# A change to a kernel

A Trainium2 kernel in Tile. Each change is traced through the code before it is run; then its result is given, and at the end why.

## The inputs

From the reference program:

~~~python
D_MODEL = 1024
BATCH = 1
SEQ = 256
DEPTH = 4
N_MIXERS = 3
MEM_LEN = 256
EPS = 1e-6
DA_HEADS = 8
DA_QK_DIM = 64
DA_V_DIM = 2 * DA_QK_DIM
Q_BLOCK = 128
REL_BUCKETS = 32
REL_MAX_DIST = 128
HG_EXPAND = 128
HG_HEADS = D_MODEL // HG_EXPAND
HG_V_DIM = D_MODEL // HG_HEADS
HG_CHUNK = 64
SG_CHUNK = 128
SG_GROUPS = 8
SG_WIDTH = D_MODEL
SG_GROUP_DIM = SG_WIDTH // SG_GROUPS
CA_HEADS = 4
CA_HEAD_DIM = D_MODEL // CA_HEADS
D_FF = int(math.ceil(8 * D_MODEL / 3 / 256)) * 256
N_A = (DEPTH + 2) // 3
N_B = (DEPTH + 1) // 3
N_C = DEPTH // 3
kernel_name = "hybrid_diffattn_hgrn2_gmlp_trunk"
_drawn_inputs = setup_inputs
def setup_inputs(seed: int = 0) -> dict:
    key = jax.random.key(seed)
    k = jax.random.split(key, 32)
    f32 = jnp.float32
    def nrm(kk, shape, scale):
        return jax.random.normal(kk, shape, f32) * scale
    def gain(kk, shape):
        return 1.0 + nrm(kk, shape, 0.02)
    D = D_MODEL
    return {
        "x": nrm(k[0], (BATCH, SEQ, D), 1.0),
        "mem": nrm(k[1], (BATCH, MEM_LEN, D), 1.0),
        "rel_bias": nrm(k[2], (DA_HEADS, REL_BUCKETS), 0.5),
        "norm_mix": gain(k[3], (DEPTH, D)),
        "norm_cross": gain(k[4], (DEPTH, D)),
        "norm_ffn": gain(k[5], (DEPTH, D)),
        "norm_mem": gain(k[6], (D,)),
        "norm_final": gain(k[7], (D,)),
        "da_w_in": nrm(k[8], (N_A, D, 3 * D), D ** -0.5),
        "da_w_out": nrm(k[9], (N_A, D, D), D ** -0.5),
        "da_lq1": nrm(k[10], (N_A, DA_QK_DIM), 0.1),
        "da_lk1": nrm(k[11], (N_A, DA_QK_DIM), 0.1),
        "da_lq2": nrm(k[12], (N_A, DA_QK_DIM), 0.1),
        "da_lk2": nrm(k[13], (N_A, DA_QK_DIM), 0.1),
        "da_subln": gain(k[14], (N_A, DA_V_DIM)),
        "hg_w_in": nrm(k[15], (N_B, D, 4 * D), D ** -0.5),
        "hg_w_out": nrm(k[16], (N_B, D, D), D ** -0.5),
        "hg_lower_bounds": nrm(k[17], (DEPTH, HG_HEADS * HG_EXPAND), 0.5),
        "hg_onorm": gain(k[18], (N_B, HG_V_DIM)),
        "sg_w_in": nrm(k[19], (N_C, D, 2 * SG_WIDTH), D ** -0.5),
        "sg_w_out": nrm(k[20], (N_C, SG_WIDTH, D), SG_WIDTH ** -0.5),
        "sg_vnorm": gain(k[21], (N_C, SG_WIDTH)),
        "sg_w_s": nrm(k[22], (N_C, SG_GROUPS, SG_CHUNK, SG_CHUNK), SG_CHUNK ** -0.5),
        "sg_b_s": 1.0 + nrm(k[23], (N_C, SG_GROUPS, SG_CHUNK), 0.1),
        "ca_w_q": nrm(k[24], (DEPTH, D, D), D ** -0.5),
        "ca_w_kv": nrm(k[25], (DEPTH, D, 2 * D), D ** -0.5),
        "ca_w_o": nrm(k[26], (DEPTH, D, D), D ** -0.5),
        "ffn_w_gu": nrm(k[27], (DEPTH, D, 2 * D_FF), D ** -0.5),
        "ffn_w_down": nrm(k[28], (DEPTH, D_FF, D), D_FF ** -0.5),
    }
def setup_inputs(seed=0):
    import zlib
    import numpy as np
    out = dict(_drawn_inputs(seed))
    spreads = {}
    factors = {'norm_cross': 8.0,
     'norm_mem': 8.0,
     'norm_final': 2.861,
     'da_subln': 2.945,
     'hg_lower_bounds': 4.333,
     'hg_onorm': 6.032,
     'sg_vnorm': 8.0}
    for name, (base, spread) in spreads.items():
        noise = np.random.default_rng([zlib.crc32(name.encode()), seed]).standard_normal(out[name].shape)
        drawn = base * np.exp(spread * noise) if base else spread * noise
        out[name] = __import__('jax').numpy.asarray(drawn.astype(out[name].dtype))
    for name, factor in factors.items():
        out[name] = (out[name] * factor).astype(out[name].dtype)
    return out
~~~

## The kernel

This version passes the check below. Parts that the changes do not touch are left out, as marked.

~~~python
import math
from contextlib import ExitStack
import numpy as np
import concourse.bass as bass
import concourse.tile as tile
from concourse import mybir
from concourse._compat import with_exitstack
F32 = mybir.dt.float32
F32R = mybir.dt.float32r
U8 = mybir.dt.uint8
AF = mybir.ActivationFunctionType
ALU = mybir.AluOpType
AX = mybir.AxisListType
P = 128
D = 1024
S = 256
DEPTH = 4
# ... lines 18 to 21 left out
N_RAW, N_SPL = 3, 3
# ... lines 23 to 33 left out
    runs, lo = [], 0
# ... lines 35 to 39 left out
def level_masks():
# ... lines 41 to 43 left out
    for e in range(7):
        half = 1 << e
        out.append((s // (2 * half) == t // (2 * half)) & ((s // half) % 2 == 0) & ((t // half) % 2 == 1))
    return np.ascontiguousarray(np.stack(out, 1).astype(np.float32))
class Trunk:
    def __init__(self, ctx, tc, a, out):
        self.tc, self.nc, self.a, self.out = tc, tc.nc, a, out
        pool = lambda name, **kw: ctx.enter_context(tc.tile_pool(name=name, **kw))
        self.pc = pool("const", bufs=1)
# ... lines 53 to 60 stand in the diff
        self.plan = []
    def slab(self, i, shape, dt=F32, name=None):
        return self.pslab.tile(shape, dt, tag=f"S{i}", name=name)
    def small(self, shape, name, dt=F32, bufs=None):
        return self.psm.tile(shape, dt, name=name, tag=name, bufs=bufs)
    def ps(self, name="ps"):
        return self.pps.tile([P, 512], F32, tag="ps", name=name)
    def plan_block(self, w, cols, nk):
        self.plan.append(len(self.units))
        for u in range(nk // 2):
            self.units.append((w, cols, u))
    def load_to(self, n):
        nc = self.nc
        while self.n_load < min(n, len(self.units)):
            w, cols, u = self.units[self.n_load]
            width = sum(c for _, c in cols)
            r = self.pw.tile([P, 2, width], F32, tag="raw", bufs=N_RAW, name="wraw")
            o = 0
            for c0, cw in cols:
                nc.sync.dma_start(
                    out=r[:, :, o : o + cw],
                    in_=w[u * 256 : (u + 1) * 256, c0 : c0 + cw].rearrange("(k p) n -> p k n", p=P),
                )
                o += cw
            self.raw[self.n_load] = r
            self.n_load += 1
# ... lines 87 to 104 left out
    def block(self, xh, xl, nk, mode, done, width=1024):
# ... lines 106 to 113 left out
        acc = {}
        def mm(key, k, kk, wh, wl, parts):
            first, last = k == 0, k == nk - 1
            if key not in acc:
                acc[key] = self.pacc.tile([P, 512], F32, tag="acc", name="acc")
# ... lines 119 to 159 left out
    def act_split(self, hi, lo, src, g=None):
        nc = self.nc
        if g is None:
            nc.scalar.copy(hi, src)
            nc.vector.tensor_tensor(lo, src, hi.bitcast(F32), op=ALU.subtract)
        else:
            nc.scalar.activation(hi, src, AF.Copy, scale=g)
            nc.vector.scalar_tensor_tensor(lo, src, g, hi.bitcast(F32), op0=ALU.mult, op1=ALU.subtract)
    def transpose_split(self, src, hi, lo, chunks, gain):
        nc = self.nc
        for c in range(0, len(chunks), 2):
            ps = self.ps("pst")
            two = chunks[c : c + 2]
            for i, (cs, _) in enumerate(two):
                for t in range(2):
                    nc.tensor.transpose(
                        ps[:, i * 256 + t * P : i * 256 + (t + 1) * P], src[:, t, cs * P : (cs + 1) * P], self.ident
                    )
            if gain is None:
                c0 = two[0][1]
                n = len(two)
                self.act_split(
# ... lines 182 to 184 left out
            else:
                for i, (_, cd) in enumerate(two):
                    self.act_split(hi[:, cd, :], lo[:, cd, :], ps[:, i * 256 : (i + 1) * 256], gain(cd))
    def power(self, out, ss, n):
        nc = self.nc
        nc.vector.tensor_scalar(out, ss, 1.0 / n, EPS, op0=ALU.mult, op1=ALU.add)
        nc.gpsimd.tensor_tensor(out, out, self.mhalf[:, : out.shape[1]], op=ALU.pow)
    def sumsq(self, acc, src):
        junk = self.small([P, 512], "junk", bufs=1)
# ... lines 194 to 206 stand in the diff
        nc, a, tc = self.nc, self.a, self.tc
# ... lines 208 to 220 stand in the diff
        nc.scalar.dma_start(out=g2[16:18, :], in_=a["da_subln"])
        nc.scalar.dma_start(out=g2[18:19, :], in_=a["hg_onorm"])
        self.ones = self.pc.tile([P, P], F32, name="ones")
# ... lines 224 to 226 left out
        self.masks = self.pc.tile([P, 8, P], U8, name="masks")
        mf = self.slab(7, [P, 8, P], name="masksf")
        nc.scalar.dma_start(out=mf, in_=a["c_masks"])
        nc.gpsimd.tensor_copy(self.masks, mf)
        self.G = self.pc.tile([P, P + 19], F32, name="G")
        ps = self.ps("psg")
        nc.tensor.transpose(ps[:, :P], g1, self.ident)
        nc.tensor.transpose(ps[:, P : P + 19], g2, self.ident[:19, :19])
# ... lines 235 to 244 left out
        m = self.small([P, 8], "lbm", bufs=1)
        nc.vector.tensor_reduce(m, lbr.rearrange("p l c -> p c l"), axis=AX.X, op=ALU.max)
        e = self.small([P, 4, 8], "lbe", bufs=1)
        nc.vector.tensor_tensor(e, lbr, m.unsqueeze(1).to_broadcast([P, 4, 8]), op=ALU.subtract)
        nc.scalar.activation(e, e, AF.Exp)
        z = self.small([P, 8], "lbz", bufs=1)
        nc.vector.tensor_reduce(z, e.rearrange("p l c -> p c l"), axis=AX.X, op=ALU.add)
        nc.vector.reciprocal(z, z)
        sm = self.small([P, 2, 8], "lbs", bufs=1)
        nc.vector.tensor_tensor(sm, e[:, 0:2, :], z.unsqueeze(1).to_broadcast([P, 2, 8]), op=ALU.mult)
        self.lb = self.pc.tile([P, 2, 8], F32, name="lb")
# ... lines 256 to 265 stand in the diff
        nc.vector.tensor_reduce(ls, pr.rearrange("p a l d -> p (a l) d"), axis=AX.X, op=ALU.add)
        nc.scalar.activation(ls, ls, AF.Exp)
        self.lam = self.pc.tile([P, 2], F32, name="lam")
        self.gsub = self.pc.tile([P, 2], F32, name="gsub")
        nc.vector.tensor_tensor(self.lam, ls[:, 0:2], ls[:, 2:4], op=ALU.subtract)
        for j in range(2):
            li = 0.8 - 0.6 * math.exp(-0.3 * (3 * j))
            nc.vector.tensor_scalar_add(self.lam[:, j : j + 1], self.lam[:, j : j + 1], li)
# ... lines 274 to 280 stand in the diff
            nc.gpsimd.tensor_copy(tb[:, 255 - hi : 256 - lo], rel[:, b : b + 1].to_broadcast([8, n]))
        self.tbd = self.pd.tile([8, 384], F32, name="tbd")
# ... lines 283 to 288 stand in the diff
                self.sumsq(ss[:, t, n : n + 1], self.mem[:, t, n * 512 : (n + 1) * 512])
        st = self.small([P, 2], "sst", bufs=2)
        nc.vector.tensor_reduce(st, ss, axis=AX.X, op=ALU.add)
        r = self.small([P, 2], "rstd", bufs=2)
        self.power(r, st, D)
        for t in range(2):
            nc.vector.tensor_scalar_mul(self.mem[:, t], self.mem[:, t], r[:, t : t + 1])
        self.mh = self.slab(0, [P, 8, 256], F32R, name="mh")
        self.ml = self.slab(1, [P, 8, 256], F32R, name="ml")
        self.transpose_split(self.mem, self.mh, self.ml, [(c, c) for c in range(8)], self.g_mem)
    def begin_norm(self, pair, gain):
        self.xh = self.slab(pair, [P, 8, 256], F32R, name="xh")
        self.xl = self.slab(pair + 1, [P, 8, 256], F32R, name="xl")
        self.xss = self.small([P, 2, 2], "ss", bufs=2)
        self.xgain = gain
    def norm_half(self, n):
        for t in range(2):
            self.sumsq(self.xss[:, t, n : n + 1], self.x[:, t, n * 512 : (n + 1) * 512])
        self.transpose_split(self.x, self.xh, self.xl, [(c, c) for c in range(4 * n, 4 * n + 4)], self.xgain)
        if n == 1:
            st = self.small([P, 2], "sst", bufs=2)
            self.nc.vector.tensor_reduce(st, self.xss, axis=AX.X, op=ALU.add)
            self.rstd = self.small([P, 2], "rstd", bufs=2)
            self.power(self.rstd, st, D)
    def into_x(self, pair, gain):
# ... lines 314 to 316 left out
        def done(t, n, ps):
            xs = self.x[:, t, n * 512 : (n + 1) * 512]
            nc.vector.tensor_tensor(xs, ps, xs, op=ALU.add)
            if t == 1:
                if gain is not None:
# ... lines 322 to 325 left out
    def final_half(self, n):
        nc = self.nc
        if n == 0:
            self.xss = self.small([P, 2, 2], "ss", bufs=2)
        for t in range(2):
            self.sumsq(self.xss[:, t, n : n + 1], self.x[:, t, n * 512 : (n + 1) * 512])
        if n == 1:
            st = self.small([P, 2], "sst", bufs=2)
            nc.vector.tensor_reduce(st, self.xss, axis=AX.X, op=ALU.add)
            r = self.small([P, 2], "rstd", bufs=2)
            self.power(r, st, D)
            y = self.slab(9, [P, 2, D], name="y")
            for t in range(2):
                for n in range(2):
                    c = slice(n * 512, (n + 1) * 512)
                    nc.vector.scalar_tensor_tensor(
                        y[:, t, c], self.x[:, t, c], r[:, t : t + 1], self.gfin[:, c], op0=ALU.mult, op1=ALU.mult
                    )
                    nc.sync.dma_start(
                        out=self.out[0].rearrange("(t p) d -> p t d", p=P)[:, t, c], in_=y[:, t, c]
                    )
# ... lines 347 to 374 stand in the diff
        xh, xl = self.chunks(self.xh), self.chunks(self.xl)
        rstd = self.rstd
        def done_k(b, ps):
            nc.vector.tensor_tensor(
                kt[:, 2 * b : 2 * b + 2, :], ps.rearrange("p (c t) -> p c t", c=2),
                self.rb.unsqueeze(1).to_broadcast([P, 2, 256]), op=ALU.mult,
            )
        def done_q(b, ps):
# ... lines 383 to 443 stand in the diff
        nc = self.nc
# ... lines 445 to 451 stand in the diff
            nc.tensor.matmul(ps, lhsT=flip, rhs=rev[:, h : h + 2, :], start=True, stop=True)
# ... lines 453 to 470 stand in the diff
                    c = slice((hp * 2 + h) * P, (hp * 2 + h + 1) * P)
                    nc.vector.scalar_tensor_tensor(
                        ov[:, h, t, :], pv[:, h, t, :], r[:, i : i + 1], times[:, t, c], op0=ALU.mult, op1=ALU.mult
                    )
        self.transpose_split(o, oh, ol, [(2 * hp, 2 * hp), (2 * hp + 1, 2 * hp + 1)], lambda c: gain)
    def hgrn2(self, l, fill):
        nc = self.nc
        rstd = self.rstd
        xh, xl = self.chunks(self.xh), self.chunks(self.xl)
        q = self.slab(9, [P, 8, 256], name="hq")
        f = self.slab(10, [P, 8, 256], name="hf")
# ... lines 482 to 488 stand in the diff
        def done_g(t, n, ps):
            nc.scalar.activation(g[:, t, n * 512 : (n + 1) * 512], ps, AF.Silu, scale=rstd[:, t : t + 1])
        def done_f(b, ps):
            fs = f[:, 2 * b : 2 * b + 2, :]
            nc.vector.tensor_tensor(
                fs, ps.rearrange("p (c t) -> p c t", c=2), self.rb.unsqueeze(1).to_broadcast([P, 2, 256]), op=ALU.mult
            )
            nc.scalar.activation(fs, fs, AF.Sigmoid)
            for c in (2 * b, 2 * b + 1):
                nc.vector.tensor_scalar(
                    f[:, c, :], f[:, c, :], self.lb[:, 1, c : c + 1], self.lb[:, 0, c : c + 1], op0=ALU.mult, op1=ALU.add
                )
            nc.vector.tensor_scalar(kk[:, 2 * b : 2 * b + 2, :], fs, -1.0, 1.0, op0=ALU.mult, op1=ALU.add)
        def done_q(b, ps):
            qs = q[:, 2 * b : 2 * b + 2, :]
            nc.vector.tensor_tensor(
# ... lines 505 to 556 stand in the diff
            pso = self.ps("pso")
            for i in range(2):
                h = 2 * hp + i
                oo = i * 256
                hv = slice(h * P, (h + 1) * P)
                nc.tensor.matmul(pso[:, oo : oo + P], lhsT=A[:, 0, h, :], rhs=v[:, 0, hv], start=True, stop=True)
                nc.tensor.matmul(pso[:, oo + P : oo + 256], lhsT=A01[:, h, :], rhs=v[:, 0, hv], start=True, stop=False)
                nc.tensor.matmul(pso[:, oo + P : oo + 256], lhsT=A[:, 1, h, :], rhs=v[:, 1, hv], start=False, stop=True)
            if hp == 0:
                oh = self.slab(10, [P, 8, 256], F32R, name="oh")
                ol = self.slab(11, [P, 8, 256], F32R, name="ol")
            self.heads_out(o, pso, hp, oh, ol, self.g_on, g)
        fill()
        self.block(self.chunks(oh), self.chunks(ol), 8, "A", self.into_x(5, self.g_cross(l)))
    def sgu(self, l, fill):
        nc, a = self.nc, self.a
        rstd = self.rstd
        xh, xl = self.chunks(self.xh), self.chunks(self.xl)
        u = self.slab(9, [P, 8, 256], name="su")
        v = self.slab(10, [P, 2, D], name="sv")
# ... lines 577 to 582 left out
        nc.gpsimd.affine_select(
            out=w, in_=w, compare_op=ALU.is_ge, fill=0.0, base=0, pattern=[[0, 8], [-1, P]], channel_multiplier=1
        )
        for hq in range(2):
            ps = self.ps("psw")
            for i in range(4):
                nc.tensor.transpose(ps[:, i * P : (i + 1) * P], w[:, hq * 4 + i, :], self.ident)
            nc.scalar.copy(wT[:, hq * 4 : hq * 4 + 4, :], ps.rearrange("p (g t) -> p g t", g=4))
        ss = self.small([P, 2, 2], "vss", bufs=1)
        def done_v(t, n, ps):
            vs = v[:, t, n * 512 : (n + 1) * 512]
# ... lines 594 to 604 stand in the diff
        rv = self.small([P, 2], "vr", bufs=1)
        self.power(rv, st, D)
# ... lines 607 to 615 stand in the diff
                gi = 2 * gp + i
                for t in range(2):
# ... lines 618 to 621 left out
                nc.vector.scalar_tensor_tensor(
                    y[:, gi, :].rearrange("p (t s) -> p t s", t=2),
                    ps[:, i * 256 : (i + 1) * 256].rearrange("p (t s) -> p t s", t=2),
                    self.g_v(gi),
# ... lines 626 to 660 stand in the diff
            nc.vector.tensor_tensor(mx, mx, nsc, op=ALU.mult)
            for t in range(2):
                nc.scalar.activation(
                    e[:, t, :], ps[:, t * 256 : (t + 1) * 256], AF.Exp,
                    bias=mx[:, t : t + 1], scale=sc[:, t : t + 1], accum_out=sm[:, t : t + 1],
                )
            nc.vector.reciprocal(sm, sm)
            for t in range(2):
                nc.vector.tensor_scalar_mul(e[:, t, :], e[:, t, :], sm[:, t : t + 1])
            pst = self.ps("pse")
            for m in range(2):
                for t in range(2):
# ... lines 673 to 689 stand in the diff
        nc = self.nc
        rstd = self.rstd
# ... lines 692 to 694 left out
        xh, xl = self.chunks(self.xh), self.chunks(self.xl)
        c0 = 0
        for bi, w in enumerate(self.FFN_COLS):
            h = tmp[:, bi % 2]
            def done(t, n, ps):
                hs = h[:, t, :w]
                if n == 0:
                    nc.scalar.activation(hs, ps[:, :w], AF.Silu, scale=rstd[:, t : t + 1])
                else:
                    nc.vector.scalar_tensor_tensor(hs, ps[:, :w], rstd[:, t : t + 1], hs, op0=ALU.mult, op1=ALU.mult)
            self.block(xh, xl, 8, "A", done, width=2 * w)
# ... lines 706 to 712 left out
        last = l == DEPTH - 1
        if last:
            self.gfin = self.pslab.tile([P, D], F32, tag="S2", name="gfin")
            nc.scalar.dma_start(out=self.gfin, in_=self.a["norm_final"].partition_broadcast(P))
        self.block(
            lambda k: hh[k // 8][:, k % 8, :], lambda k: hl[k // 8][:, k % 8, :], DFF // P, "A",
            self.into_x(5, None if last else self.g_mix(l + 1)),
        )
    def make_plan(self):
        a = self.a
        full = [(0, 1024)]
# ... lines 724 to 746 stand in the diff
                self.plan_block(a["ffn_w_gu"][l], [(c0, w), (DFF + c0, w)], 8)
                c0 += w
# ... lines 749 to 765 stand in the diff
    ctx.enter_context(tc.nc.allow_non_contiguous_dma(reason="broadcast and transposed small loads"))
    Trunk(ctx, tc, args, out).run()
_INS = [
    "x", "mem", "rel_bias", "norm_mix", "norm_cross", "norm_ffn", "norm_mem", "norm_final",
    "da_w_in", "da_w_out", "da_lq1", "da_lk1", "da_lq2", "da_lk2", "da_subln",
    "hg_w_in", "hg_w_out", "hg_lower_bounds", "hg_onorm",
    "sg_w_in", "sg_w_out", "sg_vnorm", "sg_w_s", "sg_b_s",
    "ca_w_q", "ca_w_kv", "ca_w_o", "ffn_w_gu", "ffn_w_down",
]
def build(shapes):
# ... lines 776 to 780 left out
    out = nc.dram_tensor("out_0_dram", (1, S, D), F32, kind="ExternalOutput").ap()
# ... lines 782 to 784 left out
def constants():
    return {"c_ident": np.eye(P, dtype=np.float32), "c_flip": np.eye(P, dtype=np.float32)[::-1].copy(), "c_masks": level_masks()}
# ... lines 787 to 793 left out
~~~

## The check

Each version is built for the chip and then run in the instruction-level simulator with its race detector on. The run must end, and the outputs must be finite and agree with the reference within bounds. A version can fail by a data race, a semaphore race, a deadlock, NaN or inf, wrong values, a read of memory that it has not written, or a refusal by the build. The simulator fills memory that was never written with NaN and refuses most reads of bytes that still belong to an earlier tile. Tile gives a tile its slot at its first write; tiles of one tag take their slots in the order in which the code first writes them, while other ready work may be reordered; a deadlock over slots is found when the kernel is built.

## Change 1, to the kernel above

~~~diff
--- before.py
+++ after.py
@@ -53,8 +53,8 @@
         self.pslab = pool("slab", bufs=1)
         self.pw = pool("w", bufs=1)
         self.psm = pool("small", bufs=4)
-        self.pacc = pool("acc", bufs=5, space=bass.MemoryType.PSUM)
-        self.pps = pool("ps", bufs=3, space=bass.MemoryType.PSUM)
+        self.pacc = pool("acc", bufs=4, space=bass.MemoryType.PSUM)
+        self.pps = pool("ps", bufs=4, space=bass.MemoryType.PSUM)
         self.pd = pool("scratch", bufs=1, space=bass.MemoryType.DRAM)
         self.units, self.n_load, self.n_split, self.n_used = [], 0, 0, 0
         self.raw, self.spl = {}, {}
@@ -194,13 +194,13 @@
         self.nc.scalar.activation(junk[:, : src.shape[1]], src, AF.Square, accum_out=acc)
     def rows(self, rstd):
         nc = self.nc
-        dg = self.small([P, 2, P], "dg", bufs=1)
+        rb = self.small([P, 256], "rb", bufs=1)
+        dg = rb.rearrange("p (t d) -> p t d", t=2)
         ps = self.ps("psr")
         for t in range(2):
             nc.vector.tensor_scalar_mul(dg[:, t, :], self.ident, rstd[:, t : t + 1])
         for t in range(2):
             nc.tensor.matmul(ps[:, t * P : (t + 1) * P], lhsT=self.ones, rhs=dg[:, t, :], start=True, stop=True)
-        rb = self.small([P, 256], "rb", bufs=1)
         nc.vector.tensor_copy(rb, ps[:, :256])
         return rb
     def consts(self):
@@ -208,13 +208,15 @@
         self.ident = self.pc.tile([P, P], F32, name="ident")
         nc.sync.dma_start(out=self.ident, in_=a["c_ident"])
         self.x = self.pc.tile([P, 2, D], F32, name="x")
-        self.mem = self.slab(9, [P, 2, D], name="mem")
-        nc.sync.dma_start(out=self.x, in_=a["x"][0].rearrange("(t p) d -> p t d", p=P))
+        for n in range(2):
+            for t in range(2):
+                nc.sync.dma_start(
+                    out=self.x[:, t, n * 512 : (n + 1) * 512], in_=a["x"][0, t * P : (t + 1) * P, n * 512 : (n + 1) * 512]
+                )
         gx = [a["norm_mix"], a["norm_cross"], a["norm_ffn"], a["hg_lower_bounds"]]
         g1 = self.slab(10, [P, P], name="g1")
         for i, g in enumerate(gx):
             nc.scalar.dma_start(out=g1[i * 32 : (i + 1) * 32, :], in_=g.rearrange("l (c p) -> (l c) p", p=P))
-        nc.sync.dma_start(out=self.mem, in_=a["mem"][0].rearrange("(t p) d -> p t d", p=P))
         g2 = self.slab(11, [19, P], name="g2")
         nc.scalar.dma_start(out=g2[0:8, :], in_=a["norm_mem"].rearrange("(c p) -> c p", p=P))
         nc.scalar.dma_start(out=g2[8:16, :], in_=a["sg_vnorm"].rearrange("l (c p) -> (l c) p", p=P))
@@ -256,10 +258,12 @@
         nc.vector.tensor_tensor(self.lb[:, 0, :], sm[:, 0, :], sm[:, 1, :], op=ALU.add)
         nc.vector.tensor_tensor(self.lb[:, 0, :], self.lb[:, 0, :], sm[:, 0, :], op=ALU.subtract)
         nc.vector.tensor_scalar(self.lb[:, 1, :], self.lb[:, 0, :], -1.0, 1.0, op0=ALU.mult, op1=ALU.add)
-        lq = self.small([P, 4, 2, 64], "lq", bufs=1)
+        st = self.slab(8, [P, 1280], name="start")
+        self.flip = st[:, 1152:1280]
+        lq = st[:, 0:512].rearrange("p (a l d) -> p a l d", a=4, l=2)
         for i, n in enumerate(("da_lq1", "da_lk1", "da_lq2", "da_lk2")):
             nc.scalar.dma_start(out=lq[:, i], in_=a[n].partition_broadcast(P))
-        pr = self.small([P, 2, 2, 64], "lqp", bufs=1)
+        pr = st[:, 512:768].rearrange("p (a l d) -> p a l d", a=2, l=2)
         for i in range(2):
             nc.vector.tensor_tensor(pr[:, i], lq[:, 2 * i], lq[:, 2 * i + 1], op=ALU.mult)
         ls = self.small([P, 4], "lqs", bufs=1)
@@ -274,7 +278,7 @@
             nc.vector.tensor_scalar_mul(self.gsub[:, j : j + 1], self.g_sub[:, j : j + 1], 1.0 - li)
         rel = self.small([8, BUCKETS], "rel", bufs=1)
         nc.scalar.dma_start(out=rel, in_=a["rel_bias"])
-        tb = self.small([8, 384], "tb", bufs=1)
+        tb = st[:8, 768:1152]
         nc.gpsimd.memset(tb[:, 256:384], NEG)
         for b, lo, hi in bucket_runs():
             n = hi - lo + 1
@@ -283,6 +287,8 @@
         nc.scalar.dma_start(out=self.tbd, in_=tb)
     def memory(self):
         nc = self.nc
+        self.mem = self.slab(3, [P, 2, D], name="mem")
+        nc.scalar.dma_start(out=self.mem, in_=self.a["mem"][0].rearrange("(t p) d -> p t d", p=P))
         ss = self.small([P, 2, 2], "ss", bufs=2)
         for t in range(2):
             for n in range(2):
@@ -347,28 +353,25 @@
     def chunks(self, h):
         return lambda k: h[:, k, :]
     def mem_k(self, l):
-        nc = self.nc
-        self.kT = getattr(self, "kT", {})
-        kt = self.kT[l] = self.slab(2 + l % 2, [P, 8, 256], name=f"kT{l}")
+        kh = self.slab(2, [P, 8, 256], F32R, name=f"kh{l}")
+        kl = self.slab(4, [P, 8, 256], F32R, name=f"kl{l}")
+        self.kT = (kh, kl)
         def done(b, ps):
-            nc.scalar.copy(kt[:, 2 * b : 2 * b + 2, :], ps.rearrange("p (c t) -> p c t", c=2))
+            c = slice(2 * b, 2 * b + 2)
+            self.act_split(kh[:, c, :], kl[:, c, :], ps.rearrange("p (c t) -> p c t", c=2))
         self.block(self.chunks(self.mh), self.chunks(self.ml), 8, "B", done)
     def mem_v(self, l):
-        nc = self.nc
-        v = self.vm = self.slab(4, [P, 2, D], name=f"vm{l}")
+        vh = self.slab(3, [P, 2, D], F32R, name=f"vh{l}")
+        vl = self.slab(13, [P, 2, D], F32R, name=f"vl{l}")
+        self.vm = (vh, vl)
         def done(t, n, ps):
-            nc.scalar.copy(v[:, t, n * 512 : (n + 1) * 512], ps)
+            c = slice(n * 512, (n + 1) * 512)
+            self.act_split(vh[:, t, c], vl[:, t, c], ps)
         self.block(self.chunks(self.mh), self.chunks(self.ml), 8, "A", done)
-    def head_norm(self, o_ps, o, ss, hs, n_per):
-        pass
     def diff_attention(self, l, fill):
         nc, j = self.nc, l // 3
         rel = lambda c: self.rstd[:, c : c + 1]
         bias = self.slab(12, [P, NH, 256], name="bias")
-        if l == 0:
-            self.make_bias(bias)
-        else:
-            nc.scalar.dma_start(out=bias, in_=self.biasd)
         v = self.slab(11, [P, 2, D], name="dv")
         kt = self.slab(10, [P, 8, 256], name="dk")
         qt = self.slab(9, [P, 8, 256], name="dq")
@@ -383,61 +386,85 @@
             nc.scalar.copy(qt[:, 2 * b : 2 * b + 2, :], ps.rearrange("p (c t) -> p c t", c=2))
         def done_v(t, n, ps):
             nc.scalar.mul(v[:, t, n * 512 : (n + 1) * 512], ps, rstd[:, t : t + 1])
-        self.block(xh, xl, 8, "A", done_v)
         self.rb = self.rows(rstd)
         self.block(xh, xl, 8, "B", done_k)
         sc = self.small([P, 2], "dsc", bufs=1)
         nc.vector.tensor_scalar_mul(sc, rstd, 0.125)
         self.block(xh, xl, 8, "B", done_q)
-        e_all = self.slab(14, [P, 2, 2, 384], name="de")
-        at_all = self.slab(5, [P, 2, 2, 384], name="dat")
+        if l == 0:
+            self.make_bias(bias)
+        else:
+            nc.scalar.dma_start(out=bias, in_=self.biasd)
+        aT1 = self.slab(13, [P, 8, 256], name="daT1")
+        aT0 = self.slab(14, [P, 8, P], name="daT0")
+        s0 = self.small([P, 4, 2, 2], "ds0", bufs=1)
+        tiles = ((0, P), (1, 256))
+        for hp in range(4):
+            e_all = self.slab(7 + hp % 2, [P, 1536], name="de")
+            e = (
+                e_all[:, 0:512].rearrange("p (c h m) -> p c h m", h=2, c=2),
+                e_all[:, 512:1536].rearrange("p (c h m) -> p c h m", h=2, c=2),
+            )
+            mx = self.small([P, 2, 4], "dmx", bufs=3)
+            sm = self.small([P, 2, 2, 2], "dsm", bufs=3)
+            hs = slice(2 * hp, 2 * hp + 2)
+            for t, w in tiles:
+                lg = [self.ps("pl0"), self.ps("pl1")]
+                for i in range(2):
+                    for c in range(2):
+                        r = slice(c * 64, (c + 1) * 64)
+                        nc.tensor.matmul(
+                            lg[c][:, i * w : (i + 1) * w], lhsT=qt[r, 2 * hp + i, t * P : (t + 1) * P],
+                            rhs=kt[r, 2 * hp + i, 0:w], start=True, stop=True,
+                        )
+                for c in range(2):
+                    nc.vector.scalar_tensor_tensor(
+                        e[t][:, c], lg[c][:, : 2 * w].rearrange("p (h m) -> p h m", h=2), sc[:, t : t + 1],
+                        bias[:, hs, 256 - w : 256], op0=ALU.mult, op1=ALU.add,
+                    )
+                nc.vector.tensor_reduce(
+                    mx[:, t, :], e[t].rearrange("p c h m -> p (c h) m"), axis=AX.X, op=ALU.max, negate=True
+                )
+                for c in range(2):
+                    for i in range(2):
+                        k = c * 2 + i
+                        nc.scalar.activation(
+                            e[t][:, c, i], e[t][:, c, i], AF.Exp, bias=mx[:, t, k : k + 1], accum_out=sm[:, t, c, i : i + 1]
+                        )
+            nc.vector.tensor_copy(s0[:, hp], sm[:, :, 0, :])
+            co = self.small([P, 2, 2], "dco", bufs=3)
+            nc.vector.reciprocal(co, sm[:, :, 1, :])
+            nc.vector.scalar_tensor_tensor(co, co, self.lam[:, j : j + 1], s0[:, hp], op0=ALU.mult, op1=ALU.mult)
+            for t, w in tiles:
+                for i in range(2):
+                    nc.vector.scalar_tensor_tensor(
+                        e[t][:, 0, i], e[t][:, 1, i], co[:, t, i : i + 1], e[t][:, 0, i], op0=ALU.mult, op1=ALU.subtract
+                    )
+            pt0, pt1 = self.ps("pat0"), self.ps("pat1")
+            for i in range(2):
+                nc.tensor.transpose(pt0[:, i * P : (i + 1) * P], e[0][:, 0, i], self.ident)
+                for b in range(2):
+                    o0 = i * 256 + b * P
+                    nc.tensor.transpose(pt1[:, o0 : o0 + P], e[1][:, 0, i, b * P : (b + 1) * P], self.ident)
+            nc.scalar.copy(aT0[:, hs, :], pt0[:, :256].rearrange("p (h q) -> p h q", h=2))
+            nc.scalar.copy(aT1[:, hs, :], pt1.rearrange("p (h q) -> p h q", h=2))
+        self.block(xh, xl, 8, "A", done_v)
+        if l == 0:
+            self.memory()
         o = self.slab(6, [P, 2, D], name="do")
-        oh = self.slab(7, [P, 8, 256], F32R, name="oh")
-        ol = self.slab(8, [P, 8, 256], F32R, name="ol")
         for hp in range(4):
             pso = self.ps("pso")
-            for h in (2 * hp, 2 * hp + 1):
-                e = e_all[:, h % 2]
-                lg = [self.ps("pl0"), self.ps("pl1")]
-                for c in range(2):
-                    r = slice(c * 64, (c + 1) * 64)
-                    nc.tensor.matmul(lg[c][:, 0:128], lhsT=qt[r, h, 0:128], rhs=kt[r, h, 0:128], start=True, stop=True)
-                    nc.tensor.matmul(lg[c][:, 128:384], lhsT=qt[r, h, 128:256], rhs=kt[r, h, :], start=True, stop=True)
-                mx = self.small([P, 2, 2], "dmx", bufs=3)
-                sm = self.small([P, 2, 2], "dsm", bufs=3)
-                for c in range(2):
-                    nc.vector.scalar_tensor_tensor(
-                        e[:, c, 0:128], lg[c][:, 0:128], sc[:, 0:1], bias[:, h, 128:256], op0=ALU.mult, op1=ALU.add
-                    )
-                    nc.vector.scalar_tensor_tensor(
-                        e[:, c, 128:384], lg[c][:, 128:384], sc[:, 1:2], bias[:, h, :], op0=ALU.mult, op1=ALU.add
-                    )
-                nc.vector.tensor_reduce(mx[:, :, 0], e[:, :, 0:128], axis=AX.X, op=ALU.max, negate=True)
-                nc.vector.tensor_reduce(mx[:, :, 1], e[:, :, 128:384], axis=AX.X, op=ALU.max, negate=True)
-                for c in range(2):
-                    for t, cs in ((0, slice(0, 128)), (1, slice(128, 384))):
-                        nc.scalar.activation(
-                            e[:, c, cs], e[:, c, cs], AF.Exp, bias=mx[:, c, t : t + 1], accum_out=sm[:, c, t : t + 1]
-                        )
-                nc.vector.reciprocal(sm, sm)
-                nc.vector.tensor_scalar_mul(sm[:, 1, :], sm[:, 1, :], self.lam[:, j : j + 1])
-                at = at_all[:, 0, h % 2]
-                atT = at_all[:, 1, h % 2]
-                for t, cs in ((0, slice(0, 128)), (1, slice(128, 384))):
-                    nc.vector.tensor_scalar_mul(e[:, 1, cs], e[:, 1, cs], sm[:, 1, t : t + 1])
-                    nc.vector.scalar_tensor_tensor(
-                        at[:, cs], e[:, 0, cs], sm[:, 0, t : t + 1], e[:, 1, cs], op0=ALU.mult, op1=ALU.subtract
-                    )
-                pst = self.ps("pat")
-                for b in range(3):
-                    nc.tensor.transpose(pst[:, b * P : (b + 1) * P], at[:, b * P : (b + 1) * P], self.ident)
-                nc.scalar.copy(atT, pst[:, :384])
-                oo = (h % 2) * 256
+            for i in range(2):
+                h = 2 * hp + i
+                oo = i * 256
                 hv = slice(h * P, (h + 1) * P)
-                nc.tensor.matmul(pso[:, oo : oo + P], lhsT=atT[:, 0:P], rhs=v[:, 0, hv], start=True, stop=True)
-                nc.tensor.matmul(pso[:, oo + P : oo + 256], lhsT=atT[:, P : 2 * P], rhs=v[:, 0, hv], start=True, stop=False)
-                nc.tensor.matmul(pso[:, oo + P : oo + 256], lhsT=atT[:, 2 * P :], rhs=v[:, 1, hv], start=False, stop=True)
-            self.heads_out(o, pso, hp, oh, ol, self.gsub[:, j : j + 1], None)
+                nc.tensor.matmul(pso[:, oo : oo + P], lhsT=aT0[:, h, :], rhs=v[:, 0, hv], start=True, stop=True)
+                nc.tensor.matmul(pso[:, oo + P : oo + 256], lhsT=aT1[:, h, 0:P], rhs=v[:, 0, hv], start=True, stop=False)
+                nc.tensor.matmul(pso[:, oo + P : oo + 256], lhsT=aT1[:, h, P:256], rhs=v[:, 1, hv], start=False, stop=True)
+            if hp == 0:
+                oh = self.slab(7, [P, 8, 256], F32R, name="oh")
+                ol = self.slab(8, [P, 8, 256], F32R, name="ol")
+            self.heads_out(o, pso, hp, oh, ol, self.gsub[:, j : j + 1], None, s0[:, hp])
         fill()
         self.block(self.chunks(oh), self.chunks(ol), 8, "A", self.into_x(5, self.g_cross(l)))
     def make_bias(self, bias):
@@ -445,7 +472,7 @@
         rev = self.slab(14, [P, NH, 256], name="biasrev")
         src = bass.AP(self.tbd.tensor, self.tbd.offset, [[1, P], [384, NH], [1, 256]])
         nc.scalar.dma_start(out=rev, in_=src)
-        flip = self.small([P, P], "flip", bufs=1)
+        flip = self.flip
         nc.scalar.dma_start(out=flip, in_=self.a["c_flip"])
         for h in range(0, NH, 2):
             ps = self.ps("psb")
@@ -453,18 +480,26 @@
             nc.scalar.copy(bias[:, h : h + 2, :], ps.rearrange("p (h m) -> p h m", h=2))
         self.biasd = self.pd.tile([P, NH, 256], F32, name="biasd")
         nc.scalar.dma_start(out=self.biasd, in_=bias)
-    def heads_out(self, o, pso, hp, oh, ol, gain, times):
+    def heads_out(self, o, pso, hp, oh, ol, gain, times, s0=None):
         nc = self.nc
         ov = o[:, :, hp * 256 : (hp + 1) * 256].rearrange("p t (h d) -> p h t d", h=2)
         pv = pso.rearrange("p (h t d) -> p h t d", h=2, t=2)
         ss = self.small([P, 4], "hss", bufs=2)
-        for i in range(4):
-            self.sumsq(ss[:, i : i + 1], pso[:, i * P : (i + 1) * P])
+        for h in range(2):
+            for t in range(2):
+                self.sumsq(ss[:, t * 2 + h : t * 2 + h + 1], pv[:, h, t, :])
+        if s0 is not None:
+            rs = self.small([P, 4], "hrs", bufs=2)
+            nc.vector.reciprocal(rs, s0.rearrange("p t h -> p (t h)"))
+            for _ in range(2):
+                nc.vector.tensor_tensor(ss, ss, rs, op=ALU.mult)
         r = self.small([P, 4], "hr", bufs=2)
         self.power(r, ss, P)
+        if s0 is not None:
+            nc.vector.scalar_tensor_tensor(r, r, -1.0, rs, op0=ALU.mult, op1=ALU.mult)
         for h in range(2):
             for t in range(2):
-                i = h * 2 + t
+                i = t * 2 + h
                 if times is None:
                     nc.vector.tensor_scalar_mul(ov[:, h, t, :], pv[:, h, t, :], r[:, i : i + 1])
                 else:
@@ -482,7 +517,7 @@
         kk = self.slab(11, [P, 8, 256], name="hk")
         sfx = self.slab(12, [P, 8, 256], name="hs")
         v = self.slab(14, [P, 2, D], name="hv")
-        g = self.slab(2, [P, 2, D], name="hg")
+        g = self.slab(3, [P, 2, D], name="hg")
         nc.gpsimd.memset(sfx, 1.0)
         def done_v(t, n, ps):
             nc.scalar.mul(v[:, t, n * 512 : (n + 1) * 512], ps, rstd[:, t : t + 1])
@@ -505,52 +540,54 @@
                 qs, ps.rearrange("p (c t) -> p c t", c=2), self.rb.unsqueeze(1).to_broadcast([P, 2, 256]), op=ALU.mult
             )
             nc.scalar.activation(qs, qs, AF.Silu)
-        self.block(xh, xl, 8, "A", done_v)
-        self.block(xh, xl, 8, "A", done_g)
         self.rb = self.rows(rstd)
         self.block(xh, xl, 8, "B", done_q)
         self.block(xh, xl, 8, "B", done_f)
-        qe = self.slab(5, [P, 8, 256], name="qe")
-        ke = self.slab(6, [P, 8, 256], name="ke")
+        qe = self.slab(4, [P, 8, 256], name="qe")
+        ke = self.slab(13, [P, 8, 256], name="ke")
         nc.gpsimd.memset(qe, 0.0)
         nc.gpsimd.memset(ke, 0.0)
         A = self.slab(7, [P, 2, 8, P], name="hA")
         A01 = self.slab(8, [P, 8, P], name="hA01")
         nc.gpsimd.memset(A, 0.0)
-        def scores(qs, ks, lev):
+        def scores(qs, ks, lev, hq):
             for t in range(2):
-                for hq in range(2):
+                ps = self.ps("psa")
+                for i in range(4):
+                    h = hq * 4 + i
+                    ts = slice(t * P, (t + 1) * P)
+                    nc.tensor.matmul(ps[:, i * P : (i + 1) * P], lhsT=ks[:, h, ts], rhs=qs[:, h, ts], start=True, stop=True)
+                nc.vector.copy_predicated(
+                    A[:, t, hq * 4 : hq * 4 + 4, :],
+                    self.masks[:, lev, :].unsqueeze(1).to_broadcast([P, 4, P]),
+                    ps.rearrange("p (h t) -> p h t", h=4),
+                )
+        for hq in range(2):
+            scores(q, kk, 0, hq)
+        for lev in range(8):
+            half = 1 << lev
+            nb = 256 // (2 * half)
+            for hq in range(2):
+                view = lambda x: x[:, hq * 4 : hq * 4 + 4].rearrange("p h (b s e) -> p (h b) s e", s=2, e=half)
+                fv, sv, qv, kv, qev, kev = (view(x) for x in (f, sfx, q, kk, qe, ke))
+                nc.vector.tensor_tensor(qev[:, :, 1, :], qv[:, :, 1, :], fv[:, :, 1, :], op=ALU.mult)
+                nc.gpsimd.tensor_tensor(kev[:, :, 0, :], kv[:, :, 0, :], sv[:, :, 0, :], op=ALU.mult)
+                if lev < 7:
+                    tot = fv[:, :, 1, half - 1 : half].to_broadcast([P, 4 * nb, half])
+                    nc.gpsimd.tensor_tensor(sv[:, :, 0, :], sv[:, :, 0, :], tot, op=ALU.mult)
+                    tot = fv[:, :, 0, half - 1 : half].to_broadcast([P, 4 * nb, half])
+                    nc.vector.tensor_tensor(fv[:, :, 1, :], fv[:, :, 1, :], tot, op=ALU.mult)
+                    scores(qe, ke, lev + 1, hq)
+                else:
                     ps = self.ps("psa")
                     for i in range(4):
                         h = hq * 4 + i
-                        ts = slice(t * P, (t + 1) * P)
-                        nc.tensor.matmul(ps[:, i * P : (i + 1) * P], lhsT=ks[:, h, ts], rhs=qs[:, h, ts], start=True, stop=True)
-                    nc.vector.copy_predicated(
-                        A[:, t, hq * 4 : hq * 4 + 4, :],
-                        self.masks[:, lev, :].unsqueeze(1).to_broadcast([P, 4, P]),
-                        ps.rearrange("p (h t) -> p h t", h=4),
-                    )
-        scores(q, kk, 0)
-        for lev in range(8):
-            half = 1 << lev
-            nb = 256 // (2 * half)
-            view = lambda x: x.rearrange("p h (b s e) -> p (h b) s e", s=2, e=half)
-            fv, sv, qv, kv, qev, kev = (view(x) for x in (f, sfx, q, kk, qe, ke))
-            nc.vector.tensor_tensor(qev[:, :, 1, :], qv[:, :, 1, :], fv[:, :, 1, :], op=ALU.mult)
-            nc.gpsimd.tensor_tensor(kev[:, :, 0, :], kv[:, :, 0, :], sv[:, :, 0, :], op=ALU.mult)
-            if lev < 7:
-                tot = fv[:, :, 1, half - 1 : half].to_broadcast([P, 8 * nb, half])
-                nc.gpsimd.tensor_tensor(sv[:, :, 0, :], sv[:, :, 0, :], tot, op=ALU.mult)
-                tot = fv[:, :, 0, half - 1 : half].to_broadcast([P, 8 * nb, half])
-                nc.vector.tensor_tensor(fv[:, :, 1, :], fv[:, :, 1, :], tot, op=ALU.mult)
-                scores(qe, ke, lev + 1)
-            else:
-                for hq in range(2):
-                    ps = self.ps("psa")
-                    for i in range(4):
-                        h = hq * 4 + i
-                        nc.tensor.matmul(ps[:, i * P : (i + 1) * P], lhsT=ke[:, h, 0:P], rhs=qe[:, h, P:256], start=True, stop=True)
+                        nc.tensor.matmul(
+                            ps[:, i * P : (i + 1) * P], lhsT=ke[:, h, 0:P], rhs=qe[:, h, P:256], start=True, stop=True
+                        )
                     nc.scalar.copy(A01[:, hq * 4 : hq * 4 + 4, :], ps.rearrange("p (h t) -> p h t", h=4))
+        self.block(xh, xl, 8, "A", done_v)
+        self.block(xh, xl, 8, "A", done_g)
         o = self.slab(9, [P, 2, D], name="ho")
         psos = []
         for hp in range(4):
@@ -594,11 +631,14 @@
             nc.scalar.activation(vs, ps, AF.Gelu, scale=rstd[:, t : t + 1])
             self.sumsq(ss[:, t, n : n + 1], vs)
         def done_u(b, ps):
-            us = u[:, 2 * b : 2 * b + 2, :]
+            c = slice(2 * b, 2 * b + 2)
+            us = u[:, c, :]
             nc.vector.tensor_tensor(
                 us, ps.rearrange("p (c t) -> p c t", c=2), self.rb.unsqueeze(1).to_broadcast([P, 2, 256]), op=ALU.mult
             )
             nc.scalar.activation(us, us, AF.Gelu)
+            nc.vector.tensor_tensor(y[:, c, :], y[:, c, :], us, op=ALU.mult)
+            self.act_split(oh[:, c, :], ol[:, c, :], y[:, c, :])
         self.block(xh, xl, 8, "A", done_v)
         st = self.small([P, 2], "vst", bufs=1)
         nc.vector.tensor_reduce(st, ss, axis=AX.X, op=ALU.add)
@@ -607,9 +647,6 @@
         for t in range(2):
             nc.vector.tensor_scalar_mul(v[:, t], v[:, t], rv[:, t : t + 1])
         self.rb = self.rows(rstd)
-        self.block(xh, xl, 8, "B", done_u)
-        oh = self.slab(7, [P, 8, 256], F32R, name="oh")
-        ol = self.slab(8, [P, 8, 256], F32R, name="ol")
         for gp in range(4):
             ps = self.ps("psm")
             for i in range(2):
@@ -626,35 +663,40 @@
                     bb[:, gi, :].unsqueeze(1).to_broadcast([P, 2, P]),
                     op0=ALU.mult, op1=ALU.add,
                 )
-            c = slice(2 * gp, 2 * gp + 2)
-            nc.vector.tensor_tensor(y[:, c, :], y[:, c, :], u[:, c, :], op=ALU.mult)
-            self.act_split(oh[:, c, :], ol[:, c, :], y[:, c, :])
+        oh = self.slab(7, [P, 8, 256], F32R, name="oh")
+        ol = self.slab(8, [P, 8, 256], F32R, name="ol")
+        self.block(xh, xl, 8, "B", done_u)
         fill()
         self.block(self.chunks(oh), self.chunks(ol), 8, "A", self.into_x(5, self.g_cross(l)))
-    def cross(self, l, fill):
-        nc = self.nc
-        rstd, kt, vm = self.rstd, self.kT[l], self.vm
-        qt = self.slab(9, [P, 8, 256], name="cq")
+    def cross(self, l):
+        nc = self.nc
+        rstd = self.rstd
+        kh, kl = self.kT
+        qh = self.slab(9, [P, 8, 256], F32R, name="cqh")
+        ql = self.slab(12, [P, 8, 256], F32R, name="cql")
         e_all = self.slab(10, [P, 4, 2, 256], name="ce")
-        eT_all = self.slab(11, [P, 4, 2, 256], name="ceT")
+        eh = self.slab(11, [P, 4, 2, 256], F32R, name="ceh")
+        el = self.slab(14, [P, 4, 2, 256], F32R, name="cel")
         sc = self.small([P, 2], "csc", bufs=1)
         nsc = self.small([P, 2], "cns", bufs=1)
         nc.vector.tensor_scalar_mul(sc, rstd, 0.0625)
         nc.vector.tensor_scalar_mul(nsc, rstd, -0.0625)
         def done_q(b, ps):
-            nc.scalar.copy(qt[:, 2 * b : 2 * b + 2, :], ps.rearrange("p (c t) -> p c t", c=2))
+            c = slice(2 * b, 2 * b + 2)
+            self.act_split(qh[:, c, :], ql[:, c, :], ps.rearrange("p (c t) -> p c t", c=2))
         self.block(self.chunks(self.xh), self.chunks(self.xl), 8, "B", done_q)
-        oh = self.slab(7, [P, 8, 256], F32R, name="oh")
-        ol = self.slab(8, [P, 8, 256], F32R, name="ol")
         for h in range(4):
-            e, eT = e_all[:, h], eT_all[:, h]
+            e = e_all[:, h]
             ps = self.ps("psl")
             for t in range(2):
+                n = 0
                 for d in range(2):
-                    nc.tensor.matmul(
-                        ps[:, t * 256 : (t + 1) * 256], lhsT=qt[:, 2 * h + d, t * P : (t + 1) * P], rhs=kt[:, 2 * h + d, :],
-                        start=d == 0, stop=d == 1,
-                    )
+                    for q_, k_ in ((qh, kh), (qh, kl), (ql, kh)):
+                        nc.tensor.matmul(
+                            ps[:, t * 256 : (t + 1) * 256], lhsT=q_[:, 2 * h + d, t * P : (t + 1) * P],
+                            rhs=k_[:, 2 * h + d, :], start=n == 0, stop=n == 5,
+                        )
+                        n += 1
             mx = self.small([P, 2], "cmx", bufs=3)
             sm = self.small([P, 2], "csm", bufs=3)
             nc.vector.tensor_reduce(mx, ps.rearrange("p (t m) -> p t m", t=2), axis=AX.X, op=ALU.max)
@@ -673,17 +715,24 @@
                     nc.tensor.transpose(
                         pst[:, m * 256 + t * P : m * 256 + (t + 1) * P], e[:, t, m * P : (m + 1) * P], self.ident
                     )
-            nc.scalar.copy(eT, pst.rearrange("p (m t) -> p m t", m=2))
+            self.act_split(eh[:, h], el[:, h], pst.rearrange("p (m t) -> p m t", m=2))
+        self.mem_v(l)
+        vh, vl = self.vm
+        oh = self.slab(7, [P, 8, 256], F32R, name="oh")
+        ol = self.slab(8, [P, 8, 256], F32R, name="ol")
+        for h in range(4):
             pso = self.ps("pso")
             for d in range(2):
+                c = slice((2 * h + d) * P, (2 * h + d + 1) * P)
+                n = 0
                 for m in range(2):
-                    c = slice((2 * h + d) * P, (2 * h + d + 1) * P)
-                    nc.tensor.matmul(
-                        pso[:, d * 256 : (d + 1) * 256], lhsT=vm[:, m, c], rhs=eT[:, m, :], start=m == 0, stop=m == 1
-                    )
+                    for v_, e_ in ((vh, eh), (vh, el), (vl, eh)):
+                        nc.tensor.matmul(
+                            pso[:, d * 256 : (d + 1) * 256], lhsT=v_[:, m, c], rhs=e_[:, h, m, :], start=n == 0, stop=n == 5
+                        )
+                        n += 1
             c = slice(2 * h, 2 * h + 2)
             self.act_split(oh[:, c, :], ol[:, c, :], pso.rearrange("p (c t) -> p c t", c=2))
-        fill()
         self.block(self.chunks(oh), self.chunks(ol), 8, "A", self.into_x(5, self.g_ffn(l)))
     FFN_COLS = [512] * 5 + [256]
     def ffn(self, l):
@@ -724,23 +773,17 @@
         def cols(w, *idx):
             for i in idx:
                 self.plan_block(w, [(i * 1024, 1024)], 8)
-        cols(a["ca_w_kv"][0], 0)
         for l in range(DEPTH):
             if l % 3 == 0:
-                cols(a["da_w_in"][l // 3], 2, 1, 0)
-                cols(a["ca_w_kv"][l], 1)
-                cols(a["da_w_out"][l // 3], 0)
+                cols(a["da_w_in"][l // 3], 1, 0, 2)
             elif l % 3 == 1:
-                cols(a["hg_w_in"][0], 2, 3, 0, 1)
-                cols(a["ca_w_kv"][l], 1)
-                cols(a["hg_w_out"][0], 0)
+                cols(a["hg_w_in"][0], 0, 1, 2, 3)
             else:
                 cols(a["sg_w_in"][0], 1, 0)
-                cols(a["ca_w_kv"][l], 1)
-                cols(a["sg_w_out"][0], 0)
+            cols(a["ca_w_kv"][l], 0)
+            cols((a["da_w_out"], a["hg_w_out"], a["sg_w_out"])[l % 3][l // 3], 0)
             cols(a["ca_w_q"][l], 0)
-            if l + 1 < DEPTH:
-                cols(a["ca_w_kv"][l + 1], 0)
+            cols(a["ca_w_kv"][l], 1)
             cols(a["ca_w_o"][l], 0)
             c0 = 0
             for w in self.FFN_COLS:
@@ -749,17 +792,15 @@
             self.plan_block(a["ffn_w_down"][l], full, DFF // P)
     def run(self):
         self.make_plan()
-        self.load_to(1)
         self.consts()
-        self.memory()
+        self.load_to(N_RAW)
         self.begin_norm(5, self.g_mix(0))
         self.norm_half(0)
         self.norm_half(1)
-        self.mem_k(0)
         for l in range(DEPTH):
             mixer = (self.diff_attention, self.hgrn2, self.sgu)[l % 3]
-            mixer(l, lambda: self.mem_v(l))
-            self.cross(l, (lambda: self.mem_k(l + 1)) if l + 1 < DEPTH else (lambda: None))
+            mixer(l, lambda: self.mem_k(l))
+            self.cross(l)
             self.ffn(l)
 @with_exitstack
 def trunk_kernel(ctx: ExitStack, tc: tile.TileContext, args, out):
~~~

### Trace

1. Hunks in order.
- Pools: `acc` 5→4 banks, `ps` 3→4.
- `rows`: `dg` becomes a view of `rb`.
- `consts`: x loads in four DMAs; `lq`, `pr`, `tb`, `flip` become views of `st` (S8).
- `memory`: mem in S3, loaded there.
- `mem_k`/`mem_v`: F32R pairs S2/S4 and S3/S13.
- `diff_attention`: head pairs; `e_all` S7/S8, `aT1` S13, `aT0` S14, `s0`; V block and `memory()` come later.
- `heads_out`: index `t*2+h`, `s0` scaling.
- `hgrn2`: `g` S3, `qe` S4, `ke` S13; v and g blocks come later.
- `sgu`: product moved into `done_u`.
- `cross`: three-term F32R matmuls; S9, S12, S11, S14.
- `make_plan`, `run`: new order.

2. PSUM total is 4+4 = 8 banks, the whole of it. Is four `acc` enough? A 1024-wide block has keys (t,n) = 4 in mode A and b = 0..3 in mode B, so four slots cover one block. Each `done` evacuates without a new `acc`. The `block` body is left out. In the attention loop the live `ps` tiles are lg0, lg1 for t=0, lg0, lg1 for t=1, then pt0, pt1. Each is freed by earlier-written code.

3. `rows`. DVE writes `dg`, PE reads it into `ps`, and `tensor_copy(rb, ps[:, :256])` overwrites the same bytes. The copy depends on both matmuls through `ps`, and through write-after-read on the same tile. It is ordered.

4. Does the plan match the calls? Layer 0 plan is cols 1,0,2, kv0, w_out, q, kv1, o. Calls are done_k, done_q, done_v, `fill()` = mem_k, out, cross q, mem_v, o. The old order 2,1,0 was v,k,q, so 1=k, 0=q, 2=v. For hgrn2 the old 2,3,0,1 was v,g,q,f; the new 0,1,2,3 is q,f,v,g, as called. sgu keeps 1,0 for v,u. Index `[l // 3]` is 0 for l=1,2 and 1 for l=3, which is a `da` layer with N_A=2. `memory()` runs before the first `fill()`, so `mh`/`ml` exist.

5. S8 lifetime in layer 0. `st` has ranges 0:512, 512:768, 768:1152 and 1152:1280, disjoint. Its last reader is the flip matmul in `make_bias`, and the next S8 tile is `e_all` at hp=1, written later. `flip` is DMA-written before its matmul. `rev` (S14) is released after `make_bias`, before `aT0` is written. `e_all` at hp=2 reuses S7 after the hp=0 transposes. `oh`/`ol` take S7/S8 after hp=2,3 finish. `o` (S6) is written after `done_v`'s block has read `xl`.

6. `ss` tag in `memory()` moves later. `bufs=2`: xss of the first norm, then memory's ss, st and r. `rstd` of layer 0 holds slot one of "rstd"; memory's `r` takes slot two. The next `self.rstd` needs one of the two to be released, and the first's last reader is `done_v`, already issued. No cycle arises.

7. Attention numbers. For t=0, w=128: `lg[c][:, i*128:(i+1)*128]` with bias `[:, hs, 128:256]`, as before. For t=1, w=256: columns 0:512 fill one bank, with bias 0:256. c=0 and c=1 are row tiles at partitions 0 and 64 and write different tiles `lg[0]`, `lg[1]`. The Trainium skill page "PSUM — Partial Sum Buffer" forbids different row tiles in one bank at once, and these are separate. Could slot reuse put a c=0 write into a bank lately written by c=1? Reuse waits on the DVE read of the earlier tile. `mx` order `(c h)` gives k = c*2+i. `sm[:, t, c, i]`, `s0[:, hp]` = [t,i], and `co` = lam·s0/s1. Then e0 ← e1·co − e0 = −s0·(e0/s0 − lam·e1/s1). So pso = −s0·true. In `heads_out`, ss·rs² is the true sum of squares, r = −rs·rstd, and pso·r = true·rstd. `s0` flattened `(t h)` is contiguous in [P,4,2,2] and matches `i = t*2+h`. s0 ≥ 1, since the maximum term gives exp(0). Masked entries give exp of a large negative, which is 0.

8. Transposes. `pt0` columns 0:256 are all written; `pt1` 0:512 has o0 = 0,128,256,384. `aT1[:, h, 0:P]` is keys 0:128 against queries of t=1, paired with `v[:,0]`, and P:256 pairs with `v[:,1]`. In `pso` each group is contiguous in issue order, so a later `start` clears bits only of finished groups.

9. hgrn2 slots. S2/S4 held kh0/kl0, last read in cross-0 logits. S3/S13 held vh0/vl0, last read in cross-0. `qe` S4 and `ke` S13 are therefore free, unless `ffn` slabs (lines left out) overlap. Those finish in the previous layer. `xh`/`xl` (S5/S6) stay live for the later v and g blocks, and `qe`/`ke` have left those slots, so no conflict remains. `g` (S3) is read in `heads_out`, then vh1 takes S3. `fill()` writes kl1 in S4 after the last `scores`. The head-sliced view `(h b)` merges: the h step is 256 = nb·2·half. At lev=7, nb=1. The broadcast `4*nb` fits. Heads are independent, so the hq split changes nothing.

10. sgu. `done_u` reads `y`, written by the gp loop, which now comes earlier, and `oh`/`ol`, bound before the block call. Do S7/S8 collide with `w`, `wT`, `bb`, `y`? Their slab lines (577–582) are left out. One hazard would be a tile in S5/S6 first written after the u block in the old order. `y` was such a tile: it is now written before `done_u`'s block reads xh/xl. If `y` sat in S5 or S6 its first write would have to wait for those reads. Its declaration precedes both blocks, among u (9) and v (10), and the printed lines do not show the tag.

11. cross. `qh` S9, `ql` S12, `e_all` S10, `eh` S11 and `el` S14 follow mixer tiles whose readers precede them. In hgrn2, `oh`/`ol` in S10/S11 are read by the out block before the cross writes. Logits use n = 0..5, with start at 0 and stop at 5 per t, and t=0 closes before t=1 starts. Both operands are F32R and written by `act_split`, with moving width 256. The output is a 128-partition fp32 PSUM slice at column 0 or 256. `eh[:, h]` is [P,2,256], matching `pst`. Logit scale is large (gains 8×8), and the dropped lo·lo term is second order in the rounding. `gfin` takes S2 after kh3's last read.

12. SBUF. S7 and S8 were already at least 8 KiB, and `e_all` is 6 KiB and `st` 5 KiB. S13 needs 8 KiB; whether it existed depends on left-out lines. Small tiles `dg` (1 KiB), `lq` (2), `lqp` (1), `tb` (1.5) and `flip` (0.5) are freed, 6 KiB in all. The total cannot be formed.

13. Weighing. No printed line yields a fault. Plan order, algebra and slot sequences all close. Open items are the SBUF total and the unseen slab tags in `sgu` and `ffn`. The riskiest new access is `e_all` taking S8 from `st`; it is closed by `self.make_bias(bias)` standing before the hp loop. The forecast is a pass.

Verdict before the run: it passes the check (chance of passing: 70 in 100).

### Result

The version passed the check.

## Why change 1 passed

A near version failed with a data race:

~~~text
PsumBankConflict: PSUM bank conflict (core 0): PE WRITE(pl0_725) and the earlier PE WRITE(pl0_725) both use PSUM bank 7, partitions 0-31, and nothing orders them: the earlier instruction is PE instruction #409 and engine PE is only synchronized with PE instructions through #372. PSUM collision: two Tensor Engine matmuls from different row tiles (stationary operands at SBUF partitions 0 and 64, tiling mode 64x128) write the same PSUM bank quadrant (partitions 0-127 and 0-127) without ordering. The PE array runs different row tiles of one tiling mode concurrently; on trn2 this is NRT error 1004 (PSUM_COLLISION) at 4 or more fp32 columns per matmul and silently wrong sums at 1-2 columns.
[cut]
~~~

From that version to this one (the hunks that bear on the fault; 2 others are left out):

~~~diff
--- before.py
+++ after.py
@@ -403,57 +403,50 @@
             e_all = self.slab(7 + hp % 2, [P, 1536], name="de")
             e = (
-                e_all[:, 0:512].rearrange("p (h c m) -> p h c m", h=2, c=2),
-                e_all[:, 512:1536].rearrange("p (h c m) -> p h c m", h=2, c=2),
+                e_all[:, 0:512].rearrange("p (c h m) -> p c h m", h=2, c=2),
+                e_all[:, 512:1536].rearrange("p (c h m) -> p c h m", h=2, c=2),
             )
-            lg0 = self.ps("pl0")
             mx = self.small([P, 2, 4], "dmx", bufs=3)
             sm = self.small([P, 2, 2, 2], "dsm", bufs=3)
-            for i in range(2):
-                h = 2 * hp + i
-                lg1 = self.ps("pl1")
-                for c in range(2):
-                    r = slice(c * 64, (c + 1) * 64)
-                    o0 = i * 256 + c * P
-                    nc.tensor.matmul(lg0[:, o0 : o0 + P], lhsT=qt[r, h, 0:P], rhs=kt[r, h, 0:P], start=True, stop=True)
-                    nc.tensor.matmul(
-                        lg1[:, c * 256 : (c + 1) * 256], lhsT=qt[r, h, P:256], rhs=kt[r, h, :], start=True, stop=True
-                    )
-                nc.vector.scalar_tensor_tensor(
-                    e[0][:, i], lg0[:, i * 256 : (i + 1) * 256].rearrange("p (c m) -> p c m", c=2), sc[:, 0:1],
-                    bias[:, h, P:256].unsqueeze(1).to_broadcast([P, 2, P]), op0=ALU.mult, op1=ALU.add,
-                )
-                nc.vector.scalar_tensor_tensor(
-                    e[1][:, i], lg1.rearrange("p (c m) -> p c m", c=2), sc[:, 1:2],
-                    bias[:, h, :].unsqueeze(1).to_broadcast([P, 2, 256]), op0=ALU.mult, op1=ALU.add,
-                )
-            for t, _ in tiles:
-                nc.vector.tensor_reduce(
-                    mx[:, t, :], e[t].rearrange("p h c m -> p (h c) m"), axis=AX.X, op=ALU.max, negate=True
-                )
-            for t, _ in tiles:
+            hs = slice(2 * hp, 2 * hp + 2)
+            for t, w in tiles:
+                lg = [self.ps("pl0"), self.ps("pl1")]
                 for i in range(2):
                     for c in range(2):
-                        k = i * 2 + c
+                        r = slice(c * 64, (c + 1) * 64)
+                        nc.tensor.matmul(
+                            lg[c][:, i * w : (i + 1) * w], lhsT=qt[r, 2 * hp + i, t * P : (t + 1) * P],
+                            rhs=kt[r, 2 * hp + i, 0:w], start=True, stop=True,
+                        )
+                for c in range(2):
+                    nc.vector.scalar_tensor_tensor(
+                        e[t][:, c], lg[c][:, : 2 * w].rearrange("p (h m) -> p h m", h=2), sc[:, t : t + 1],
+                        bias[:, hs, 256 - w : 256], op0=ALU.mult, op1=ALU.add,
+                    )
+                nc.vector.tensor_reduce(
+                    mx[:, t, :], e[t].rearrange("p c h m -> p (c h) m"), axis=AX.X, op=ALU.max, negate=True
+                )
+                for c in range(2):
+                    for i in range(2):
+                        k = c * 2 + i
                         nc.scalar.activation(
-                            e[t][:, i, c], e[t][:, i, c], AF.Exp, bias=mx[:, t, k : k + 1], accum_out=sm[:, t, i, c : c + 1]
+                            e[t][:, c, i], e[t][:, c, i], AF.Exp, bias=mx[:, t, k : k + 1], accum_out=sm[:, t, c, i : i + 1]
                         )
-            nc.vector.tensor_copy(s0[:, hp], sm[:, :, :, 0])
+            nc.vector.tensor_copy(s0[:, hp], sm[:, :, 0, :])
             co = self.small([P, 2, 2], "dco", bufs=3)
-            nc.vector.reciprocal(co, sm[:, :, :, 1])
+            nc.vector.reciprocal(co, sm[:, :, 1, :])
             nc.vector.scalar_tensor_tensor(co, co, self.lam[:, j : j + 1], s0[:, hp], op0=ALU.mult, op1=ALU.mult)
             for t, w in tiles:
                 for i in range(2):
                     nc.vector.scalar_tensor_tensor(
-                        e[t][:, i, 0], e[t][:, i, 1], co[:, t, i : i + 1], e[t][:, i, 0], op0=ALU.mult, op1=ALU.subtract
+                        e[t][:, 0, i], e[t][:, 1, i], co[:, t, i : i + 1], e[t][:, 0, i], op0=ALU.mult, op1=ALU.subtract
                     )
             pt0, pt1 = self.ps("pat0"), self.ps("pat1")
             for i in range(2):
-                nc.tensor.transpose(pt0[:, i * P : (i + 1) * P], e[0][:, i, 0], self.ident)
+                nc.tensor.transpose(pt0[:, i * P : (i + 1) * P], e[0][:, 0, i], self.ident)
                 for b in range(2):
                     o0 = i * 256 + b * P
-                    nc.tensor.transpose(pt1[:, o0 : o0 + P], e[1][:, i, 0, b * P : (b + 1) * P], self.ident)
-            c = slice(2 * hp, 2 * hp + 2)
-            nc.scalar.copy(aT0[:, c, :], pt0[:, :256].rearrange("p (h q) -> p h q", h=2))
-            nc.scalar.copy(aT1[:, c, :], pt1.rearrange("p (h q) -> p h q", h=2))
+                    nc.tensor.transpose(pt1[:, o0 : o0 + P], e[1][:, 0, i, b * P : (b + 1) * P], self.ident)
+            nc.scalar.copy(aT0[:, hs, :], pt0[:, :256].rearrange("p (h q) -> p h q", h=2))
+            nc.scalar.copy(aT1[:, hs, :], pt1.rearrange("p (h q) -> p h q", h=2))
         self.block(xh, xl, 8, "A", done_v)
         if l == 0:
~~~

The most fragile place is the logits of `diff_attention`. `r = slice(c * 64, (c + 1) * 64)` puts the stationary operand `qt[r, ...]` at partition 0 for c=0 and at 64 for c=1, which makes two PE row tiles. The deciding rule is in the Trainium skill page "PSUM — Partial Sum Buffer": different row tiles must not write one bank at the same time, and software has to keep them apart. The message states the same rule.

The near version wrote `lg0[:, o0 : o0 + P]` with `o0 = i * 256 + c * P`. For i=0 the two row tiles wrote columns 0:128 and 128:256 of one tile. The message names `pl0_725` twice, with operands at partitions 0 and 64, so the two writes are a c=0 and a c=1 matmul into `lg0`. Disjoint columns did not protect them. `lg1[:, c * 256 : (c + 1) * 256]` has the same shape of fault; the printed part of the message does not report it.

This version allocates `lg = [self.ps("pl0"), self.ps("pl1")]` and writes `lg[c][:, i * w : (i + 1) * w]`. A `[P, 512]` fp32 tile fills one 2 KiB bank, so each bank takes one row tile and the heads share its columns. The kernel before the change was protected by the same `lg[c]` indexing. A chip run: not run.

The trace in hindsight. Step 7 decided it: it found the row tiles at partitions 0 and 64 and closed them on the separate tiles `lg[0]` and `lg[1]`. Step 13 named the S8 handover as the riskiest access, while the near run points to the `lg[c]` banks.

Three steps rested on left-out lines: step 2 on the `block` body for four `acc` slots, step 9 on the `ffn` slab tags, and step 10 on the tag and declaration of `y`. Step 12 rested on them too, for S13, and left the SBUF total unformed. The pass settles all four: the kernel fits, and the build found no slot cycle.

To carry over. When matmuls with fewer than 128 contraction rows are repacked into shared PSUM tiles, list the start partition of each stationary operand against the tile it writes. Matmuls from different row tiles of one tiling mode must not write the same PSUM bank quadrant without ordering, even when their columns are disjoint: give them different tiles, or put a wait or an explicit drain between them.
